# A change to a kernel

A Trainium2 kernel in Tile for eight cores. Each change is traced through the code before it is run; then its result is given, and at the end why.

## The inputs

From the reference program:

~~~python
D_MODEL = 1024
BATCH = 1
SEQ = 512
DEPTH = 1
GRID_W = 64
CTX_LEN = 256
CONV_W = 1024
CONV_K = 3
N_HEADS = 16
HEAD_DIM = 64
ATTN_W = N_HEADS * HEAD_DIM
WIN_ROWS_MAX = 8
WIN_COLS = 16
ROPE_BASE = 10000.0
EPS = 1e-6
N_BRANCH = 2
IN_SIZES = [CONV_W] * 4 + [ATTN_W] * 4 + [D_MODEL] * N_BRANCH
IN_COLS = sum(IN_SIZES)
K_OFF = 4 * CONV_W + ATTN_W
V_END = 4 * CONV_W + 3 * ATTN_W
kernel_name = "hybrid_gated_conv_neighbourhood_attn_block"
_drawn_inputs = setup_float32
def setup_float32(seed: int = 0) -> dict:
    key = jax.random.key(0)
    ks = jax.random.split(key, 16)
    f32 = jnp.float32
    nrm = lambda k, shape, s: jax.random.normal(k, shape, f32) * s
    return {
        "x": nrm(ks[0], (BATCH, SEQ, D_MODEL), 1.0),
        "c": nrm(ks[1], (BATCH, D_MODEL), 1.0),
        "ctx": nrm(ks[2], (BATCH, CTX_LEN, D_MODEL), 1.0),
        "c_ctx": nrm(ks[3], (D_MODEL,), 1.0),
        "w_mod": nrm(ks[4], (DEPTH, D_MODEL, 3 * D_MODEL), D_MODEL ** -0.5),
        "b_mod": nrm(ks[5], (DEPTH, 3 * D_MODEL), 0.02),
        "pre_g": 1.0 + nrm(ks[6], (DEPTH, D_MODEL), 0.05),
        "post_g": 1.0 + nrm(ks[7], (DEPTH, D_MODEL), 0.05),
        "w_in": nrm(ks[8], (DEPTH, D_MODEL, IN_COLS), D_MODEL ** -0.5),
        "conv_w": nrm(ks[9], (DEPTH, CONV_K, CONV_W), CONV_K ** -0.5),
        "conv_b": nrm(ks[10], (DEPTH, CONV_W), 0.02),
        "rpb": nrm(ks[11], (DEPTH, N_HEADS, 2 * WIN_ROWS_MAX - 1, 2 * WIN_COLS - 1), 0.1),
        "w_out_conv": nrm(ks[12], (DEPTH, CONV_W, D_MODEL), CONV_W ** -0.5),
        "w_out_attn": nrm(ks[13], (DEPTH, ATTN_W, D_MODEL), ATTN_W ** -0.5),
        "w_o": nrm(ks[14], (DEPTH, D_MODEL, D_MODEL), D_MODEL ** -0.5),
    }
def setup_float32(seed=0):
    import zlib
    import numpy as np
    out = dict(_drawn_inputs(seed))
    spreads = {}
    factors = {'conv_b': 8.0, 'rpb': 8.0}
    for name, (base, spread) in spreads.items():
        noise = np.random.default_rng([zlib.crc32(name.encode()), seed]).standard_normal(out[name].shape)
        drawn = base * np.exp(spread * noise) if base else spread * noise
        out[name] = __import__('jax').numpy.asarray(drawn.astype(out[name].dtype))
    for name, factor in factors.items():
        out[name] = (out[name] * factor).astype(out[name].dtype)
    return out
def setup_inputs():
    return {k: jnp.asarray(v).astype(jnp.bfloat16) for k, v in setup_float32(0).items()}
~~~

## The kernel

This version passes the check below.

~~~python
import numpy as np
import concourse.bass as bass
from concourse import mybir
AL = ("core_a", "core_b", "hbm")
BF = mybir.dt.bfloat16
F32 = mybir.dt.float32
ACTF = mybir.ActivationFunctionType
ALU = mybir.AluOpType
AX = mybir.AxisListType
NEG = -1.0e30
def input_shard_spec():
    return {
        "w_mod": (None, None, AL),
        "b_mod": (None, AL),
        "conv_w": (None, None, AL),
        "conv_b": (None, AL),
        "rpb": (None, AL, None, None),
    }
def _const_tables():
    import ml_dtypes
    ident = np.eye(128, dtype=np.float32)
    rot = np.zeros((128, 128), np.float32)
    for h in range(2):
        for q in range(2):
            o = h * 64 + q * 32
            for i in range(16):
                rot[o + 16 + i, o + i] = -1.0
                rot[o + i, o + 16 + i] = 1.0
    gg, rr, jj = np.meshgrid(np.arange(8), np.arange(8), np.arange(8), indexing="ij")
    t = (rr * 64 + gg * 8 + jj).reshape(-1)
    inv = 10000.0 ** (-np.arange(0, 32, 2, dtype=np.float32) / 32)
    ar = (t // 64).astype(np.float32)[:, None] * inv
    ac = (t % 64).astype(np.float32)[:, None] * inv
    ang = np.concatenate([ar, ar, ac, ac], axis=-1).T
    ang = np.concatenate([ang, ang], axis=0)
    cs = np.concatenate([ident, rot], axis=1)
    trig = np.concatenate([np.cos(ang), np.sin(ang)], axis=1)
    mask = np.full((2, 8, 8, 3, 32), NEG, np.float32)
    for ty, i in enumerate((0, 1, 3)):
        for m in range(16):
            c = 16 * i + m
            s = min(max(c - 8, 0), 48)
            for x in range(32):
                kc = 16 * i - 8 + x
                if 0 <= kc < 64 and s <= kc < s + 16:
                    mask[m // 8, :, m % 8, ty, x] = 0.0
    mask = mask.reshape(128, 96)
    sel = np.zeros((16, 8, 2, 8, 8), np.float32)
    for r in range(8):
        for m in range(16):
            sel[15 - m, r, m // 8, r, m % 8] = 1.0
    sel = sel.reshape(16, 1024)
    pair = np.zeros((128, 128), np.float32)
    for i in range(128):
        pair[i, i] = 1.0
        pair[i, (i + 64) % 128] = 1.0
    b = ml_dtypes.bfloat16
    return cs.astype(b), trig.astype(b), mask.astype(b), sel.astype(b), pair
def kernel(tc, ins, outs):
    nc = tc.nc
    out = outs[0]
    G = [list(range(8))]
    cs_np, trig_np, mask_np, sel_np, pair_np = _const_tables()
    cs_d = nc.inline_tensor(cs_np, name="c_cs")
    trig_d = nc.inline_tensor(trig_np, name="c_trig")
    mask_d = nc.inline_tensor(mask_np, name="c_mask")
    sel_d = nc.inline_tensor(sel_np, name="c_sel")
    pair_d = nc.inline_tensor(pair_np, name="c_pair")
    mm = nc.tensor.matmul
    from contextlib import ExitStack
    with ExitStack() as es:
        P = es.enter_context(tc.sbuf_pool(name="persist", bufs=1))
        W = es.enter_context(tc.sbuf_pool(name="work", bufs=2))
        PS = es.enter_context(tc.psum_pool(name="ps", bufs=2))
        ET = mybir.EngineType
        es.enter_context(tc.manual_schedule(engines={ET.PE, ET.Activation, ET.DVE, ET.Pool, ET.SP}))
        def acc():
            return PS.tile([128, 512], F32, name="acc", tag="acc", bufs=2)
        def sbank(shape=(128, 512), dt=F32):
            return PS.tile(list(shape), dt, name="s", tag="s", bufs=4)
        mod = P.tile([128, 8, 6], F32, name="mod")
        uar = P.tile([128, 8, 64], BF, name="uar")
        gr = P.tile([128, 8, 2, 64], BF, name="gr")
        ubr = P.tile([128, 8, 64], BF, name="ubr")
        fin = P.tile([128, 2, 8, 256], BF, name="fin")
        cc = es.enter_context(tc.collective(replica_groups=G, shared_outs=[mod[:], uar[:], gr[:], ubr[:], fin[:]], sems=6))
        sems = list(cc.sems)
        def exchange(dst, src, **pattern):
            r0 = sems.pop(0)
            inc = cc.remote_dma_broadcast_einops(dst, src, remote_sem=r0, **pattern)
            cc.wait_inc(r0, inc, acquire=[dst])
        packa = P.tile([16, 128], BF, name="packa")
        packc = P.tile([4, 128], BF, name="packc")
        pack = P.tile([11, 128], BF, name="pack")
        cs = P.tile([128, 2, 128], BF, name="cs")
        ident, rot = cs[:, 0, :], cs[:, 1, :]
        xs = P.tile([128, 6, 1024], BF, name="xs")
        xg = ins["x"][0].rearrange("(r t j) c -> t r j c", r=8, t=4)
        cr = ins["ctx"][0].rearrange("(t p) c -> t p c", p=128)
        wm = P.tile([128, 8, 384], BF, name="wm")
        wmr = ins["w_mod"][0].rearrange("(k p) c -> p k c", p=128)
        def load_x(t):
            nc.sync.dma_start(out=xs[:, t, :], in_=xg[t])
        wv = ins["w_in"][0].rearrange("(k p) (j c) -> p k j c", p=128, j=10)
        wt = {}
        late_loads = []
        def load_w(j):
            wt[j] = P.tile([128, 8, 128], BF, name=f"w{j}")
            return nc.sync.dma_start(out=wt[j][:], in_=wv[:, :, j, bass.ds(pid * 128, 128)])
        nc.scalar.dma_start(out=packa[0:8, :], in_=ins["c"][0, :].rearrange("(k p) -> k p", p=128))
        nc.scalar.dma_start(out=packa[8:16, :], in_=ins["c_ctx"][:].rearrange("(k p) -> k p", p=128))
        nc.scalar.dma_start(out=pack[8:11, :], in_=ins["b_mod"][0, :].rearrange("(k p) -> k p", p=128))
        nc.scalar.dma_start(out=pack[0:8, :], in_=ins["pre_g"][0, :].rearrange("(k p) -> k p", p=128))
        nc.gpsimd.dma_start(out=cs[:], in_=cs_d[:].rearrange("p (a b) -> p a b", a=2))
        for t in range(4):
            load_x(t)
        nc.sync.dma_start(out=wm[:, 0:4, :], in_=wmr[:, 0:4, :])
        nc.sync.dma_start(out=wm[:, 4:8, :], in_=wmr[:, 4:8, :])
        pid = nc.sync.partition_id()
        load_w(5)
        late_loads.append(load_w(4))
        T = P.tile([16, 30, 32], BF, name="T")
        nc.vector.memset(T[:], 0.0)
        wz = P.tile([128, 512], BF, name="wz")
        nc.vector.memset(wz[:], 0.0)
        r_ = ins["rpb"][0]
        src = bass.AP(tensor=r_.tensor, offset=0, ap=[[1, 8], [31, 30], [1, 24]])
        nc.gpsimd.dma_start(out=T[0:8, :, 8:32], in_=src)
        nc.gpsimd.dma_start(out=T[8:16, :, 0:24], in_=src)
        sel = P.tile([16, 8, 128], BF, name="sel")
        nc.gpsimd.dma_start(out=sel[:], in_=sel_d[:].rearrange("p (a b) -> p a b", a=8))
        nc.gpsimd.dma_start(out=packc[0:3, :], in_=ins["conv_w"][0])
        nc.gpsimd.dma_start(out=packc[3:4, :], in_=ins["conv_b"][:])
        mask = P.tile([128, 3, 32], BF, name="mask")
        nc.gpsimd.dma_start(out=mask[:], in_=mask_d[:].rearrange("p (a c) -> p a c", a=3))
        trig = P.tile([128, 2, 512], BF, name="trig")
        d = nc.sync.dma_start(out=trig[:], in_=trig_d[:].rearrange("p (a b) -> p a b", a=2))
        late_loads.append(d)
        cosT, sinT = trig[:, 0, :], trig[:, 1, :]
        load_w(6)
        nc.sync.dma_start(out=xs[:, 4, :], in_=cr[0])
        nc.sync.dma_start(out=xs[:, 5, :], in_=cr[1])
        for j in (7, 1, 2, 3, 0):
            load_w(j)
        wg = P.tile([128, 8, 256], BF, name="wg")
        gv = ins["w_in"][0].rearrange("(k p) c -> p k c", p=128)
        nc.sync.dma_start(out=wg[:], in_=gv[:, :, bass.ds(pid * 256 + 8192, 256)])
        pair = P.tile([128, 128], F32, name="pair")
        nc.sync.dma_start(out=pair[:], in_=pair_d[:])
        wo = {}
        for nm in ("w_out_conv", "w_out_attn", "w_o"):
            wo[nm] = P.tile([128, 8, 1024], BF, name=nm)
            src = ins[nm][0].rearrange("(k p) c -> p k c", p=128)
            for q in range(2):
                nc.sync.dma_start(out=wo[nm][:, 4 * q : 4 * q + 4, :], in_=src[:, 4 * q : 4 * q + 4, :])
        xo = P.tile([128, 512], BF, name="xo")
        pg = P.tile([128, 512], BF, name="pg")
        for h in range(2):
            nc.sync.dma_start(out=xo[64 * h : 64 * h + 64, :], in_=ins["x"][0, bass.ds(pid * 64, 64), 512 * h : 512 * h + 512])
            nc.sync.dma_start(out=pg[64 * h : 64 * h + 64, :], in_=ins["post_g"][0:1, 512 * h : 512 * h + 512].to_broadcast([64, 512]))
        mhalf = P.tile([128, 8], F32, name="mhalf")
        nc.vector.memset(mhalf[:], -0.5)
        SYNC = mybir.DependencyInfo(mybir.DependencyClass.Sync, mybir.DependencyReason.DATA)
        NOSYNC = mybir.DependencyInfo(mybir.DependencyClass.NoSync, mybir.DependencyReason.DATA)
        def after(op, *prev):
            for p_ in prev:
                tc.add_manual_dep(op.ins, p_.ins.name, NOSYNC, reason="order")
        wps = acc()
        def warm(n):
            for _ in range(n):
                mm(wps[:], wz[:, 0:128], wz[:], start=True, stop=True)
        hT = P.tile([128, 8, 768], BF, name="hT")
        junk = P.tile([128, 1024], BF, name="junk")
        junk2 = P.tile([128, 1024], BF, name="junk2")
        def square(dst, t, eng):
            if eng == "a":
                nc.scalar.activation(junk[:], xs[:, t, :], ACTF.Square, scale=1.0 / 32.0, accum_out=dst)
            else:
                nc.vector.scalar_tensor_tensor(junk2[:], xs[:, t, :], 1.0 / 1024.0, xs[:, t, :], op0=ALU.mult, op1=ALU.mult, accum_out=dst)
        def rstd(ssq):
            se = W.tile([128, 2], F32, name="se", bufs=3)
            nc.vector.tensor_scalar(se[:], ssq[:], 1e-6, None, op0=ALU.add)
            rs = W.tile([128, 2], F32, name="rs", bufs=3)
            return rs, nc.gpsimd.tensor_tensor(rs[:], se[:], mhalf[:, 0:2], op=ALU.pow)
        def normed(t, rs):
            xn = W.tile([128, 1024], BF, name="xn", bufs=4)
            nc.vector.tensor_scalar(xn[:], xs[:, t, :], rs, None, op0=ALU.mult)
            return xn
        warm(7)
        pk_ps = PS.tile([128, 32], BF, name="pk_ps", tag="o", bufs=1)
        nc.tensor.transpose(pk_ps[:, 0:16], packa[:], ident[0:16, 0:16])
        cola = P.tile([128, 16], F32, name="cola")
        nc.vector.tensor_copy(cola[:], pk_ps[:, 0:16])
        ssq0 = W.tile([128, 2], F32, name="ssq", bufs=3)
        ssq1 = W.tile([128, 2], F32, name="ssq", bufs=3)
        square(ssq0[:, 0:1], 0, "a")
        square(ssq0[:, 1:2], 1, "v")
        tc0 = W.tile([128, 16], F32, name="tc0")
        nc.scalar.activation(tc0[:], cola[:], ACTF.Tanh, scale=0.5)
        square(ssq1[:, 0:1], 2, "a")
        square(ssq1[:, 1:2], 3, "a")
        silu2 = P.tile([128, 16], BF, name="silu2")
        nc.vector.scalar_tensor_tensor(silu2[:], tc0[:], 1.0, cola[:], op0=ALU.add, op1=ALU.mult)
        rs0, _ = rstd(ssq0)
        warm(7)
        pb_ps = PS.tile([128, 16], BF, name="pb_ps", tag="o", bufs=1)
        nc.tensor.transpose(pb_ps[:, 0:11], pack[:], ident[0:11, 0:11])
        cols = P.tile([128, 11], F32, name="cols")
        nc.vector.tensor_copy(cols[:], pb_ps[:, 0:11])
        bps = []
        def bias_mm(h):
            bp = acc()[:, 0:256].rearrange("p (a b) -> p a b", a=8)
            for r in range(8):
                mm(bp, sel[:, r, :], T[:, 15 * h + 7 - r : 15 * h + 15 - r, :], start=(r == 0), stop=(r == 7))
            bps.append(bp)
        xt_ps = [sbank((128, 2, 512), BF) for i in range(4)]
        def x_tr(t, xn):
            for k in range(8):
                dst = xt_ps[k // 2][:, k % 2, 128 * t : 128 * t + 128].rearrange("p (g r j) -> p r g j", g=2, r=8)
                nc.tensor.transpose(dst, xn[:, 128 * k : 128 * k + 128], ident)
        xn0, xn1 = normed(0, rs0[:, 0:1]), normed(1, rs0[:, 1:2])
        bias_mm(0)
        x_tr(0, xn0)
        sl = silu2[:].rearrange("p (t k) -> p k t", t=2)
        mod_ps = PS.tile([128, 3, 2], F32, name="mod_ps", tag="o", bufs=1)
        for j in range(3):
            for k in range(8):
                mod_mm = mm(mod_ps[:, j, :], wm[:, k, 128 * j : 128 * j + 128], sl[:, k, :], start=(k == 0), stop=(k == 7))
        rs1, pow1 = rstd(ssq1)
        modl = P.tile([128, 3, 2], F32, name="modl")
        dm = nc.vector.scalar_tensor_tensor(modl[:], mod_ps[:], 0.5, cols[:, 8:11].unsqueeze(2).to_broadcast([128, 3, 2]), op0=ALU.mult, op1=ALU.add)
        for d in late_loads:
            tc.add_manual_dep(d.ins, dm.ins.name, SYNC, reason="keep the queues short for the exchange")
        exchange(mod[:], modl[:].rearrange("p a b -> p (a b)"), repeat="R p f -> S p R f")
        modv = mod[:].rearrange("p r (j t) -> p (r j) t", t=2)
        x_tr(1, xn1)
        xn2, xn3 = normed(2, rs1[:, 0:1]), normed(3, rs1[:, 1:2])
        bias_mm(1)
        brs = []
        for h in range(2):
            braw = W.tile([128, 4, 8, 8], BF, name="braw")
            nc.scalar.copy(braw[:], bps[h].rearrange("p r (g j) -> p g r j", g=4))
            brs.append(braw)
        bias = P.tile([128, 2, 3, 4, 64], BF, name="bias")
        for h in range(2):
            for ty in range(3):
                mk = mask[:, ty, :].rearrange("p (g o j) -> p g o j", g=4, o=1).to_broadcast([128, 4, 8, 8])
                nc.gpsimd.tensor_tensor(bias[:, h, ty].rearrange("p g (r j) -> p g r j", r=8), brs[h][:], mk, op=ALU.add)
        x_tr(2, xn2)
        x_tr(3, xn3)
        pc_ps = PS.tile([128, 8], BF, name="pc_ps", tag="o", bufs=1)
        nc.tensor.transpose(pc_ps[:, 0:4], packc[:], ident[0:4, 0:4])
        cwh = P.tile([128, 4], F32, name="cwh")
        nc.vector.tensor_scalar(cwh[:], pc_ps[:, 0:4], 0.5, None, op0=ALU.mult)
        sfac = P.tile([128, 2, 8], F32, name="sfac")
        for t in range(2):
            nc.vector.scalar_tensor_tensor(sfac[:, t, :], modv[:, 8:16, t], 1.0, cols[:, 0:8], op0=ALU.add, op1=ALU.mult)
        def modulate(a, b, t, srcs):
            for k in range(8):
                if k in (1, 4, 6):
                    nc.scalar.activation(hT[:, k, a:b], srcs[k], ACTF.Identity, scale=sfac[:, t, k : k + 1], bias=modv[:, k, t : t + 1])
                else:
                    nc.vector.tensor_scalar(hT[:, k, a:b], srcs[k], sfac[:, t, k : k + 1], modv[:, k, t : t + 1], op0=ALU.mult, op1=ALU.add)
        modulate(0, 512, 0, [xt_ps[k // 2][:, k % 2, :] for k in range(8)])
        def proj(j):
            a = acc()
            for k in range(8):
                mm(a[:], wt[j][:, k, :], hT[:, k, 0:512], start=(k == 0), stop=(k == 7))
            return a
        kT = P.tile([128, 512], BF, name="kT")
        qT = P.tile([128, 512], BF, name="qT")
        ka, qa = acc(), acc()
        for k in range(8):
            for a, j in ((ka, 5), (qa, 4)):
                mm(a[:], wt[j][:, k, :], hT[:, k, 0:512], start=(k == 0), stop=(k == 7))
        lins = []
        for a, sc in ((ka, 1.0), (qa, 0.125)):
            lin = W.tile([128, 512], BF, name="lin")
            nc.scalar.mul(lin[:], a[:], sc)
            lins.append(lin)
        def rot_mm(lin):
            rp = sbank()
            mm(rp[:], rot, lin[:], start=True, stop=True)
            return rp
        def rope(dst, lin, rp):
            t1 = W.tile([128, 512], BF, name="t1")
            nc.vector.tensor_mul(t1[:], lin[:], cosT)
            t2 = W.tile([128, 512], BF, name="t2")
            nc.vector.tensor_mul(t2[:], rp[:], sinT)
            nc.vector.tensor_add(dst[:], t1[:], t2[:])
        vv = P.tile([128, 6, 128], BF, name="vv")
        va = acc()
        def v_blk(blk):
            for k in range(8):
                mm(va[:, 128 * blk : 128 * blk + 128], hT[:, k, 128 * blk - 64 : 128 * blk + 64], wt[6][:, k, :], start=(k == 0), stop=(k == 7))
        v_blk(1)
        v_blk(2)
        rpk = rot_mm(lins[0])
        rope(kT, lins[0], rpk)
        v_blk(3)
        rpq = rot_mm(lins[1])
        rope(qT, lins[1], rpq)
        for k in range(8):
            for e, g in ((0, 7), (64, 0)):
                mm(va[e : e + 64, 0:128], hT[:, k, 64 * g : 64 * g + 64], wt[6][:, k, :], start=(k == 0), stop=(k == 7))
        ssqc = W.tile([128, 2], F32, name="ssq", bufs=3)
        square(ssqc[:, 0:1], 4, "a")
        nc.scalar.mul(vv[:, 0:4, :].rearrange("p b c -> p (b c)"), va[:], 0.5)
        square(ssqc[:, 1:2], 5, "a")
        szb = P.tile([128, 512], BF, name="szb")
        zb = proj(7)
        rsc, _ = rstd(ssqc)
        xn4, xn5 = normed(4, rsc[:, 0:1]), normed(5, rsc[:, 1:2])
        ct_ps = [sbank((128, 4, 256), BF) for i in range(2)]
        cg = acc()
        def cg_mm(ks):
            for k in ks:
                mm(cg[:], wt[1][:, k, :], hT[:, k, 0:512], start=(k == 0), stop=(k == 7))
        cg_mm(range(0, 4))
        for t, xn in ((4, xn4), (5, xn5)):
            for k in range(8):
                nc.tensor.transpose(ct_ps[k // 4][:, k % 4, 128 * (t - 4) : 128 * (t - 4) + 128], xn[:, 128 * k : 128 * k + 128], ident)
        tz = W.tile([128, 512], BF, name="tz")
        nc.scalar.activation(tz[:], zb[:], ACTF.Tanh, scale=0.5)
        nc.vector.scalar_tensor_tensor(szb[:], tz[:], 1.0, zb[:], op0=ALU.add, op1=ALU.mult)
        modulate(512, 768, 1, [ct_ps[k // 4][:, k % 4, :] for k in range(8)])
        cg_mm(range(4, 8))
        ca = acc()
        for k in range(8):
            mm(ca[:, 0:256], wt[5][:, k, :], hT[:, k, 512:768], start=(k == 0), stop=(k == 7))
        kcT = P.tile([128, 256], BF, name="kcT")
        for blk in range(2):
            for k in range(8):
                mm(ca[:, 256 + 128 * blk : 384 + 128 * blk], hT[:, k, 512 + 128 * blk : 640 + 128 * blk], wt[6][:, k, :], start=(k == 0), stop=(k == 7))
        nc.scalar.copy(kcT[:], ca[:, 0:256])
        nc.vector.tensor_scalar(vv[:, 4:6, :].rearrange("p b c -> p (b c)"), ca[:, 256:512], 0.5, None, op0=ALU.mult)
        cgs = W.tile([128, 512], BF, name="cgs")
        nc.scalar.copy(cgs[:], cg[:])
        ub = P.tile([128, 512], BF, name="ub")
        ubv = ub[:].rearrange("p (r g j) -> p r g j", r=8, g=8)
        gv3 = lambda a: a.rearrange("p (g r j) -> p g r j", g=8, r=8)
        nat = lambda a: a.rearrange("p (r g j) -> p g r j", g=8, r=8)
        edge_p = {}
        for i in (0, 3):
            for h in range(2):
                e = P.tile([128, 512], BF, name=f"ep{i}{h}")
                nc.gpsimd.memset(e[:, 0:64] if i == 0 else e[:, 448:512], 0.0)
                edge_p[i, h] = e
        hs = [slice(64 * h, 64 * h + 64) for h in range(2)]
        class Tile_:
            def __init__(s, i):
                s.i = i
                s.g0, s.g1 = max(2 * i - 1, 0), min(2 * i + 3, 8)
                s.nw = 64 * (s.g1 - s.g0)
                s.ty = (0, 1, 1, 2)[i]
                s.wlo = {0: 64, 3: 256}.get(i, 0)
                s.clo = 0 if i == 3 else 256
                s.lo, s.hi = min(s.wlo, s.clo), max(s.wlo + s.nw, s.clo + 256)
                s.vblk = [(0, 1, 4, 5), (1, 2, 4, 5), (2, 3, 4, 5), (4, 5, 3, 0)][i]
                s.q = slice(128 * i, 128 * i + 128)
            def scores(s):
                gk = 1 if s.i == 0 else 0
                s.S = [sbank() for _ in range(2)]
                w = slice(s.wlo, s.wlo + s.nw)
                for h in range(2):
                    mm(s.S[h][:, w], ident, bias[:, h, s.ty].rearrange("p a b -> p (a b)")[:, 64 * gk : 64 * gk + s.nw], start=True, stop=False)
                for h in range(2):
                    mm(s.S[h][:, w], qT[hs[h], s.q], kT[hs[h], 64 * s.g0 : 64 * s.g1], start=False, stop=True)
                for h in range(2):
                    mm(s.S[h][:, s.clo : s.clo + 256], qT[hs[h], s.q], kcT[hs[h], :], start=True, stop=True)
                s.p, s.sm = [], []
                for h in range(2):
                    nmx = W.tile([128, 1], F32, name="nmx", bufs=4)
                    nc.vector.tensor_reduce(nmx[:], s.S[h][:, s.lo : s.hi], axis=AX.X, op=ALU.max, negate=True)
                    p = W.tile([128, 512], BF, name="p", bufs=4)
                    sm = W.tile([128, 1], F32, name="sm", bufs=4)
                    nc.scalar.activation(p[:, s.lo : s.hi], s.S[h][:, s.lo : s.hi], ACTF.Exp, bias=nmx[:], accum_out=sm[:])
                    s.p.append(p)
                    s.sm.append(sm)
            def normalise(s):
                s.pn = []
                for h in range(2):
                    rc = W.tile([128, 1], F32, name="rc", bufs=4)
                    nc.vector.reciprocal(rc[:], s.sm[h][:])
                    pn = edge_p.get((s.i, h)) or W.tile([128, 512], BF, name="pn", bufs=4)
                    nc.vector.tensor_scalar(pn[:, s.lo : s.hi], s.p[h][:, s.lo : s.hi], rc[:], None, op0=ALU.mult)
                    s.pn.append(pn)
            def flip(s):
                s.tp = PS.tile([128, 2, 4, 128], BF, name="tp", tag="tp", bufs=1)
                s.pt = W.tile([128, 2, 4, 128], BF, name="pt", bufs=2)
                for h in range(2):
                    for b in range(4):
                        nc.tensor.transpose(s.tp[:, h, b, :], s.pn[h][:, 128 * b : 128 * b + 128], ident)
                nc.vector.tensor_copy(s.pt[:, 0], s.tp[:, 0])
                nc.scalar.copy(s.pt[:, 1], s.tp[:, 1])
            def values(s):
                o = PS.tile([128, 128], F32, name="o", tag="o", bufs=1)
                for b, vb in enumerate(s.vblk):
                    for h in range(2):
                        mm(o[hs[h], :], vv[:, vb, hs[h]], s.pt[:, h, b, :], start=(b == 0), stop=(b == 3))
                i = s.i
                nc.vector.tensor_mul(ubv[:, :, 2 * i : 2 * i + 2].rearrange("p r g j -> p g r j"), o[:].rearrange("p (g r j) -> p g r j", g=2, r=8), szb[:, s.q].rearrange("p (g r j) -> p g r j", g=2, r=8))
        u = P.tile([128, 514], BF, name="u")
        nc.gpsimd.memset(u[:, 0:1], 0.0)
        nc.gpsimd.memset(u[:, 513:514], 0.0)
        gs = P.tile([128, 8, 2, 64], BF, name="gs")
        def gate_piece(t):
            ga = acc()
            for k in range(8):
                mm(ga[:], wg[:, k, 128 * t : 128 * t + 128], hT[:, k, 0:512], start=(k == 0), stop=(k == 7))
            gt_ = W.tile([128, 512], F32, name="gt_")
            nc.scalar.activation(gt_[:], ga[:], ACTF.Tanh, scale=0.5)
            nc.gpsimd.tensor_scalar(gs[:, :, t, :].rearrange("p s (g j) -> p g s j", g=8), gv3(gt_[:]), 0.5, 0.5, op0=ALU.mult, op1=ALU.add)
        def a2a(dst, src):
            exchange(dst, src, rearrange="R p S f -> S p R f")
        q_ = [Tile_(i) for i in range(4)]
        q_[0].scores()
        xi = proj(2)
        q_[0].normalise()
        q_[1].scores()
        nc.vector.tensor_mul(nat(u[:, 1:513]), gv3(xi[:]), gv3(cgs[:]))
        q_[0].flip()
        za = proj(3)
        q_[1].normalise()
        q_[0].values()
        q_[2].scores()
        ta = W.tile([128, 512], BF, name="ta")
        nc.scalar.activation(ta[:], za[:], ACTF.Tanh, scale=0.5)
        sza = W.tile([128, 512], BF, name="sza")
        nc.vector.scalar_tensor_tensor(sza[:], ta[:], 1.0, za[:], op0=ALU.add, op1=ALU.mult)
        q_[1].flip()
        cv0 = W.tile([128, 512], F32, name="cv0")
        nc.gpsimd.tensor_scalar(cv0[:], u[:, 0:512], cwh[:, 0:1], cwh[:, 3:4], op0=ALU.mult, op1=ALU.add)
        bg = proj(0)
        q_[2].normalise()
        q_[1].values()
        q_[3].scores()
        bz = W.tile([128, 512], BF, name="bz")
        nc.vector.tensor_mul(nat(bz[:]), gv3(bg[:]), gv3(sza[:]))
        q_[2].flip()
        gate_piece(0)
        q_[3].normalise()
        q_[2].values()
        cv1 = W.tile([128, 512], F32, name="cv1")
        nc.vector.scalar_tensor_tensor(cv1[:], u[:, 1:513], cwh[:, 1:2], cv0[:], op0=ALU.mult, op1=ALU.add)
        q_[3].flip()
        gate_piece(1)
        cv2 = W.tile([128, 512], F32, name="cv2")
        nc.vector.scalar_tensor_tensor(cv2[:], u[:, 2:514], cwh[:, 2:3], cv1[:], op0=ALU.mult, op1=ALU.add)
        ua = P.tile([128, 512], BF, name="ua")
        nc.vector.tensor_mul(ua[:], cv2[:], bz[:])
        a2a(uar[:], ua[:].rearrange("p (s f) -> p s f", s=8))
        q_[3].values()
        a2a(gr[:].rearrange("p a b c -> p a (b c)"), gs[:].rearrange("p a b c -> p a (b c)"))
        a2a(ubr[:], ub[:].rearrange("p (s f) -> p s f", s=8))
        gm = acc()
        gtb = P.tile([128, 8], BF, name="gtb")
        nc.vector.tensor_copy(gtb[:], modv[:, 16:24, 0])
        for b in range(4):
            for hf in range(2):
                mm(gm[64 * hf : 64 * hf + 64, 128 * b : 128 * b + 128], gtb[:, 4 * hf + b : 4 * hf + b + 1].to_broadcast([128, 64]), ident, start=True, stop=True)
        gp = P.tile([128, 512], BF, name="gp")
        nc.vector.tensor_mul(gp[:], gm[:], pg[:])
        def rows_mm(w, u_):
            a = acc()
            for ob in range(8):
                for cb in range(8):
                    mm(a[:, 64 * ob : 64 * ob + 64], w[:, cb, 128 * ob : 128 * ob + 128], u_[:, cb, :], start=(cb == 0), stop=(cb == 7))
            return a
        ya = rows_mm(wo["w_out_conv"], uar)
        m1 = P.tile([128, 512], F32, name="m1")
        nc.vector.tensor_mul(m1[:], ya[:], gr[:, 0:4].rearrange("p a b c -> p (a b c)"))
        mg = P.tile([128, 8, 64], BF, name="mg")
        for hf in range(2):
            yb = sbank((128, 256))
            for ob in range(4):
                for cb in range(8):
                    mm(yb[:, 64 * ob : 64 * ob + 64], wo["w_out_attn"][:, cb, 128 * (4 * hf + ob) : 128 * (4 * hf + ob) + 128], ubr[:, cb, :], start=(cb == 0), stop=(cb == 7))
            m2 = W.tile([128, 256], F32, name="m2")
            nc.vector.tensor_mul(m2[:], yb[:], gr[:, 4:8].rearrange("p a b c -> p (a b c)")[:, 256 * hf : 256 * hf + 256])
            nc.vector.tensor_add(mg[:, 4 * hf : 4 * hf + 4].rearrange("p a b -> p (a b)"), m1[:, 256 * hf : 256 * hf + 256], m2[:])
        y = acc()
        for k in range(8):
            for hf in range(2):
                mm(y[64 * hf : 64 * hf + 64, :], mg[:, k, :], wo["w_o"][:, k, 512 * hf : 512 * hf + 512], start=(k == 0), stop=(k == 7))
        ssq = P.tile([128, 1], F32, name="ssqy")
        nc.scalar.activation(junk[:, 0:512], y[:], ACTF.Square, scale=1.0 / 32.0, accum_out=ssq[:])
        yg = P.tile([128, 512], F32, name="yg")
        nc.vector.tensor_mul(yg[:], y[:], gp[:])
        sp = PS.tile([128, 1], F32, name="sp", tag="o", bufs=1)
        mm(sp[:], pair[:], ssq[:], start=True, stop=True)
        se = P.tile([128, 1], F32, name="sey")
        nc.vector.tensor_scalar(se[:], sp[:], 1e-6, None, op0=ALU.add)
        rs = P.tile([128, 1], F32, name="rsy")
        nc.gpsimd.tensor_tensor(rs[:], se[:], mhalf[:, 0:1], op=ALU.pow)
        ot = P.tile([128, 512], BF, name="ot")
        for q in range(2):
            cq = slice(256 * q, 256 * q + 256)
            nc.vector.scalar_tensor_tensor(ot[:, cq], yg[:, cq], rs[:], xo[:, cq], op0=ALU.mult, op1=ALU.add)
        ov = out[0].rearrange("(a p) c -> p a c", p=64)
        for q in range(2):
            exchange(fin[:, q], ot[:, 256 * q : 256 * q + 256], repeat="R p f -> S p R f")
        for q in range(2):
            for hf in range(2):
                nc.sync.dma_start(out=ov[:, :, 512 * hf + 256 * q : 512 * hf + 256 * q + 256], in_=fin[64 * hf : 64 * hf + 64, q])
~~~

## The check

Each version is built for the chip and then run in the instruction-level simulator with its race detector on. The run must end, and the outputs must be finite and agree with the reference within bounds. A version can fail by a data race, a semaphore race, a deadlock, NaN or inf, wrong values, a read of memory that it has not written, or a refusal by the build. The simulator fills memory that was never written with NaN and refuses most reads of bytes that still belong to an earlier tile. Tile gives a tile its slot at its first write; tiles of one tag take their slots in the order in which the code first writes them, while other ready work may be reordered; a deadlock over slots is found when the kernel is built.

## Change 1, to the kernel above

~~~diff
--- before.py
+++ after.py
@@ -52,8 +52,7 @@
     sel = sel.reshape(16, 1024)
     pair = np.zeros((128, 128), np.float32)
     for i in range(128):
-        pair[i, i] = 1.0
-        pair[i, (i + 64) % 128] = 1.0
+        pair[i, i % 32 :: 32] = 1.0
     b = ml_dtypes.bfloat16
     return cs.astype(b), trig.astype(b), mask.astype(b), sel.astype(b), pair
 def kernel(tc, ins, outs):
@@ -81,9 +80,9 @@
         mod = P.tile([128, 8, 6], F32, name="mod")
         uar = P.tile([128, 8, 64], BF, name="uar")
         gr = P.tile([128, 8, 2, 64], BF, name="gr")
-        ubr = P.tile([128, 8, 64], BF, name="ubr")
+        ubr = P.tile([128, 2, 8, 32], BF, name="ubr")
         fin = P.tile([128, 2, 8, 256], BF, name="fin")
-        cc = es.enter_context(tc.collective(replica_groups=G, shared_outs=[mod[:], uar[:], gr[:], ubr[:], fin[:]], sems=6))
+        cc = es.enter_context(tc.collective(replica_groups=G, shared_outs=[mod[:], uar[:], gr[:], ubr[:], fin[:]], sems=7))
         sems = list(cc.sems)
         def exchange(dst, src, **pattern):
             r0 = sems.pop(0)
@@ -112,10 +111,11 @@
         nc.scalar.dma_start(out=pack[8:11, :], in_=ins["b_mod"][0, :].rearrange("(k p) -> k p", p=128))
         nc.scalar.dma_start(out=pack[0:8, :], in_=ins["pre_g"][0, :].rearrange("(k p) -> k p", p=128))
         nc.gpsimd.dma_start(out=cs[:], in_=cs_d[:].rearrange("p (a b) -> p a b", a=2))
-        for t in range(4):
+        for t in range(3):
             load_x(t)
         nc.sync.dma_start(out=wm[:, 0:4, :], in_=wmr[:, 0:4, :])
         nc.sync.dma_start(out=wm[:, 4:8, :], in_=wmr[:, 4:8, :])
+        load_x(3)
         pid = nc.sync.partition_id()
         load_w(5)
         late_loads.append(load_w(4))
@@ -134,12 +134,11 @@
         mask = P.tile([128, 3, 32], BF, name="mask")
         nc.gpsimd.dma_start(out=mask[:], in_=mask_d[:].rearrange("p (a c) -> p a c", a=3))
         trig = P.tile([128, 2, 512], BF, name="trig")
-        d = nc.sync.dma_start(out=trig[:], in_=trig_d[:].rearrange("p (a b) -> p a b", a=2))
-        late_loads.append(d)
         cosT, sinT = trig[:, 0, :], trig[:, 1, :]
-        load_w(6)
         nc.sync.dma_start(out=xs[:, 4, :], in_=cr[0])
         nc.sync.dma_start(out=xs[:, 5, :], in_=cr[1])
+        nc.sync.dma_start(out=trig[:], in_=trig_d[:].rearrange("p (a b) -> p a b", a=2))
+        load_w(6)
         for j in (7, 1, 2, 3, 0):
             load_w(j)
         wg = P.tile([128, 8, 256], BF, name="wg")
@@ -153,11 +152,12 @@
             src = ins[nm][0].rearrange("(k p) c -> p k c", p=128)
             for q in range(2):
                 nc.sync.dma_start(out=wo[nm][:, 4 * q : 4 * q + 4, :], in_=src[:, 4 * q : 4 * q + 4, :])
-        xo = P.tile([128, 512], BF, name="xo")
-        pg = P.tile([128, 512], BF, name="pg")
-        for h in range(2):
-            nc.sync.dma_start(out=xo[64 * h : 64 * h + 64, :], in_=ins["x"][0, bass.ds(pid * 64, 64), 512 * h : 512 * h + 512])
-            nc.sync.dma_start(out=pg[64 * h : 64 * h + 64, :], in_=ins["post_g"][0:1, 512 * h : 512 * h + 512].to_broadcast([64, 512]))
+        xo = P.tile([128, 2, 256], BF, name="xo")
+        pg = P.tile([128, 256], BF, name="pg")
+        for ph in range(2):
+            nc.sync.dma_start(out=xo[:, ph, :], in_=ins["x"][0, bass.ds(pid * 64 + 32 * ph, 32), :].rearrange("t (q c) -> q t c", q=4))
+        pgs = ins["post_g"][0]
+        nc.sync.dma_start(out=pg[:], in_=bass.AP(tensor=pgs.tensor, offset=0, ap=[[256, 4], [0, 32], [1, 256]]))
         mhalf = P.tile([128, 8], F32, name="mhalf")
         nc.vector.memset(mhalf[:], -0.5)
         SYNC = mybir.DependencyInfo(mybir.DependencyClass.Sync, mybir.DependencyReason.DATA)
@@ -235,6 +235,8 @@
         modv = mod[:].rearrange("p r (j t) -> p (r j) t", t=2)
         x_tr(1, xn1)
         xn2, xn3 = normed(2, rs1[:, 0:1]), normed(3, rs1[:, 1:2])
+        x_tr(2, xn2)
+        x_tr(3, xn3)
         bias_mm(1)
         brs = []
         for h in range(2):
@@ -246,22 +248,21 @@
             for ty in range(3):
                 mk = mask[:, ty, :].rearrange("p (g o j) -> p g o j", g=4, o=1).to_broadcast([128, 4, 8, 8])
                 nc.gpsimd.tensor_tensor(bias[:, h, ty].rearrange("p g (r j) -> p g r j", r=8), brs[h][:], mk, op=ALU.add)
-        x_tr(2, xn2)
-        x_tr(3, xn3)
+        sfac = P.tile([128, 2, 8], F32, name="sfac")
+        for t in range(2):
+            nc.vector.scalar_tensor_tensor(sfac[:, t, :], modv[:, 8:16, t], 1.0, cols[:, 0:8], op0=ALU.add, op1=ALU.mult)
+        def modulate(a, b, t, srcs, plan):
+            for k, e in plan:
+                if e == "a":
+                    nc.scalar.activation(hT[:, k, a:b], srcs[k], ACTF.Identity, scale=sfac[:, t, k : k + 1], bias=modv[:, k, t : t + 1])
+                else:
+                    nc.vector.tensor_scalar(hT[:, k, a:b], srcs[k], sfac[:, t, k : k + 1], modv[:, k, t : t + 1], op0=ALU.mult, op1=ALU.add)
+        K_ORDER = (0, 2, 1, 4, 3, 5, 6, 7)
+        modulate(0, 512, 0, [xt_ps[k // 2][:, k % 2, :] for k in range(8)], [(k, "a" if k in (2, 3, 6) else "v") for k in K_ORDER])
         pc_ps = PS.tile([128, 8], BF, name="pc_ps", tag="o", bufs=1)
         nc.tensor.transpose(pc_ps[:, 0:4], packc[:], ident[0:4, 0:4])
         cwh = P.tile([128, 4], F32, name="cwh")
         nc.vector.tensor_scalar(cwh[:], pc_ps[:, 0:4], 0.5, None, op0=ALU.mult)
-        sfac = P.tile([128, 2, 8], F32, name="sfac")
-        for t in range(2):
-            nc.vector.scalar_tensor_tensor(sfac[:, t, :], modv[:, 8:16, t], 1.0, cols[:, 0:8], op0=ALU.add, op1=ALU.mult)
-        def modulate(a, b, t, srcs):
-            for k in range(8):
-                if k in (1, 4, 6):
-                    nc.scalar.activation(hT[:, k, a:b], srcs[k], ACTF.Identity, scale=sfac[:, t, k : k + 1], bias=modv[:, k, t : t + 1])
-                else:
-                    nc.vector.tensor_scalar(hT[:, k, a:b], srcs[k], sfac[:, t, k : k + 1], modv[:, k, t : t + 1], op0=ALU.mult, op1=ALU.add)
-        modulate(0, 512, 0, [xt_ps[k // 2][:, k % 2, :] for k in range(8)])
         def proj(j):
             a = acc()
             for k in range(8):
@@ -270,9 +271,18 @@
         kT = P.tile([128, 512], BF, name="kT")
         qT = P.tile([128, 512], BF, name="qT")
         ka, qa = acc(), acc()
-        for k in range(8):
+        for n, k in enumerate(K_ORDER):
             for a, j in ((ka, 5), (qa, 4)):
-                mm(a[:], wt[j][:, k, :], hT[:, k, 0:512], start=(k == 0), stop=(k == 7))
+                mm(a[:], wt[j][:, k, :], hT[:, k, 0:512], start=(n == 0), stop=(n == 7))
+        ssqc = W.tile([128, 2], F32, name="ssq", bufs=3)
+        square(ssqc[:, 0:1], 4, "a")
+        square(ssqc[:, 1:2], 5, "a")
+        rsc, _ = rstd(ssqc)
+        xn4, xn5 = normed(4, rsc[:, 0:1]), normed(5, rsc[:, 1:2])
+        ct_ps = [sbank((128, 4, 256), BF) for i in range(2)]
+        def ctx_tr(t, xn):
+            for k in range(8):
+                nc.tensor.transpose(ct_ps[k // 4][:, k % 4, 128 * (t - 4) : 128 * (t - 4) + 128], xn[:, 128 * k : 128 * k + 128], ident)
         lins = []
         for a, sc in ((ka, 1.0), (qa, 0.125)):
             lin = W.tile([128, 512], BF, name="lin")
@@ -289,7 +299,7 @@
             nc.vector.tensor_mul(t2[:], rp[:], sinT)
             nc.vector.tensor_add(dst[:], t1[:], t2[:])
         vv = P.tile([128, 6, 128], BF, name="vv")
-        va = acc()
+        va = sbank()
         def v_blk(blk):
             for k in range(8):
                 mm(va[:, 128 * blk : 128 * blk + 128], hT[:, k, 128 * blk - 64 : 128 * blk + 64], wt[6][:, k, :], start=(k == 0), stop=(k == 7))
@@ -297,47 +307,32 @@
         v_blk(2)
         rpk = rot_mm(lins[0])
         rope(kT, lins[0], rpk)
+        ctx_tr(4, xn4)
         v_blk(3)
         rpq = rot_mm(lins[1])
         rope(qT, lins[1], rpq)
+        ctx_tr(5, xn5)
         for k in range(8):
             for e, g in ((0, 7), (64, 0)):
                 mm(va[e : e + 64, 0:128], hT[:, k, 64 * g : 64 * g + 64], wt[6][:, k, :], start=(k == 0), stop=(k == 7))
-        ssqc = W.tile([128, 2], F32, name="ssq", bufs=3)
-        square(ssqc[:, 0:1], 4, "a")
         nc.scalar.mul(vv[:, 0:4, :].rearrange("p b c -> p (b c)"), va[:], 0.5)
-        square(ssqc[:, 1:2], 5, "a")
+        modulate(512, 768, 1, [ct_ps[k // 4][:, k % 4, :] for k in range(8)], [(k, "a" if k in (4, 5, 6) else "v") for k in (0, 4, 1, 2, 5, 3, 6, 7)])
         szb = P.tile([128, 512], BF, name="szb")
         zb = proj(7)
-        rsc, _ = rstd(ssqc)
-        xn4, xn5 = normed(4, rsc[:, 0:1]), normed(5, rsc[:, 1:2])
-        ct_ps = [sbank((128, 4, 256), BF) for i in range(2)]
-        cg = acc()
-        def cg_mm(ks):
-            for k in ks:
-                mm(cg[:], wt[1][:, k, :], hT[:, k, 0:512], start=(k == 0), stop=(k == 7))
-        cg_mm(range(0, 4))
-        for t, xn in ((4, xn4), (5, xn5)):
-            for k in range(8):
-                nc.tensor.transpose(ct_ps[k // 4][:, k % 4, 128 * (t - 4) : 128 * (t - 4) + 128], xn[:, 128 * k : 128 * k + 128], ident)
         tz = W.tile([128, 512], BF, name="tz")
         nc.scalar.activation(tz[:], zb[:], ACTF.Tanh, scale=0.5)
-        nc.vector.scalar_tensor_tensor(szb[:], tz[:], 1.0, zb[:], op0=ALU.add, op1=ALU.mult)
-        modulate(512, 768, 1, [ct_ps[k // 4][:, k % 4, :] for k in range(8)])
-        cg_mm(range(4, 8))
         ca = acc()
-        for k in range(8):
-            mm(ca[:, 0:256], wt[5][:, k, :], hT[:, k, 512:768], start=(k == 0), stop=(k == 7))
+        for n, k in enumerate((0, 4, 1, 2, 5, 3, 6, 7)):
+            mm(ca[:, 0:256], wt[5][:, k, :], hT[:, k, 512:768], start=(n == 0), stop=(n == 7))
         kcT = P.tile([128, 256], BF, name="kcT")
         for blk in range(2):
             for k in range(8):
                 mm(ca[:, 256 + 128 * blk : 384 + 128 * blk], hT[:, k, 512 + 128 * blk : 640 + 128 * blk], wt[6][:, k, :], start=(k == 0), stop=(k == 7))
+        nc.vector.scalar_tensor_tensor(szb[:], tz[:], 1.0, zb[:], op0=ALU.add, op1=ALU.mult)
         nc.scalar.copy(kcT[:], ca[:, 0:256])
-        nc.vector.tensor_scalar(vv[:, 4:6, :].rearrange("p b c -> p (b c)"), ca[:, 256:512], 0.5, None, op0=ALU.mult)
-        cgs = W.tile([128, 512], BF, name="cgs")
-        nc.scalar.copy(cgs[:], cg[:])
-        ub = P.tile([128, 512], BF, name="ub")
-        ubv = ub[:].rearrange("p (r g j) -> p r g j", r=8, g=8)
+        nc.scalar.mul(vv[:, 4:6, :].rearrange("p b c -> p (b c)"), ca[:, 256:512], 0.5)
+        ub = P.tile([128, 2, 8, 32], BF, name="ub")
+        ubv = ub[:].rearrange("p a r (g j) -> p a r g j", g=4)
         gv3 = lambda a: a.rearrange("p (g r j) -> p g r j", g=8, r=8)
         nat = lambda a: a.rearrange("p (r g j) -> p g r j", g=8, r=8)
         edge_p = {}
@@ -398,8 +393,8 @@
                 for b, vb in enumerate(s.vblk):
                     for h in range(2):
                         mm(o[hs[h], :], vv[:, vb, hs[h]], s.pt[:, h, b, :], start=(b == 0), stop=(b == 3))
-                i = s.i
-                nc.vector.tensor_mul(ubv[:, :, 2 * i : 2 * i + 2].rearrange("p r g j -> p g r j"), o[:].rearrange("p (g r j) -> p g r j", g=2, r=8), szb[:, s.q].rearrange("p (g r j) -> p g r j", g=2, r=8))
+                ph, g = s.i // 2, 2 * (s.i % 2)
+                nc.vector.tensor_mul(ubv[:, ph, :, g : g + 2].rearrange("p r g j -> p g r j"), o[:].rearrange("p (g r j) -> p g r j", g=2, r=8), szb[:, s.q].rearrange("p (g r j) -> p g r j", g=2, r=8))
         u = P.tile([128, 514], BF, name="u")
         nc.gpsimd.memset(u[:, 0:1], 0.0)
         nc.gpsimd.memset(u[:, 513:514], 0.0)
@@ -415,91 +410,98 @@
             exchange(dst, src, rearrange="R p S f -> S p R f")
         q_ = [Tile_(i) for i in range(4)]
         q_[0].scores()
-        xi = proj(2)
+        cg = proj(1)
+        cgs = W.tile([128, 512], BF, name="cgs")
+        nc.scalar.copy(cgs[:], cg[:])
         q_[0].normalise()
         q_[1].scores()
+        xi = proj(2)
+        q_[0].flip()
         nc.vector.tensor_mul(nat(u[:, 1:513]), gv3(xi[:]), gv3(cgs[:]))
-        q_[0].flip()
+        cv0 = W.tile([128, 512], F32, name="cv0")
+        nc.gpsimd.tensor_scalar(cv0[:], u[:, 0:512], cwh[:, 0:1], cwh[:, 3:4], op0=ALU.mult, op1=ALU.add)
+        cv1 = W.tile([128, 512], F32, name="cv1")
+        nc.gpsimd.scalar_tensor_tensor(cv1[:], u[:, 1:513], cwh[:, 1:2], cv0[:], op0=ALU.mult, op1=ALU.add)
+        cv2 = W.tile([128, 512], F32, name="cv2")
+        nc.gpsimd.scalar_tensor_tensor(cv2[:], u[:, 2:514], cwh[:, 2:3], cv1[:], op0=ALU.mult, op1=ALU.add)
         za = proj(3)
         q_[1].normalise()
         q_[0].values()
         q_[2].scores()
         ta = W.tile([128, 512], BF, name="ta")
         nc.scalar.activation(ta[:], za[:], ACTF.Tanh, scale=0.5)
+        q_[1].flip()
         sza = W.tile([128, 512], BF, name="sza")
         nc.vector.scalar_tensor_tensor(sza[:], ta[:], 1.0, za[:], op0=ALU.add, op1=ALU.mult)
-        q_[1].flip()
-        cv0 = W.tile([128, 512], F32, name="cv0")
-        nc.gpsimd.tensor_scalar(cv0[:], u[:, 0:512], cwh[:, 0:1], cwh[:, 3:4], op0=ALU.mult, op1=ALU.add)
         bg = proj(0)
+        q_[1].values()
+        a2a(ubr[:, 0], ub[:, 0])
         q_[2].normalise()
-        q_[1].values()
         q_[3].scores()
         bz = W.tile([128, 512], BF, name="bz")
         nc.vector.tensor_mul(nat(bz[:]), gv3(bg[:]), gv3(sza[:]))
         q_[2].flip()
+        ua = P.tile([128, 512], BF, name="ua")
+        nc.vector.tensor_mul(ua[:], cv2[:], bz[:])
+        a2a(uar[:], ua[:].rearrange("p (s f) -> p s f", s=8))
         gate_piece(0)
         q_[3].normalise()
         q_[2].values()
-        cv1 = W.tile([128, 512], F32, name="cv1")
-        nc.vector.scalar_tensor_tensor(cv1[:], u[:, 1:513], cwh[:, 1:2], cv0[:], op0=ALU.mult, op1=ALU.add)
+        gate_piece(1)
+        a2a(gr[:].rearrange("p a b c -> p a (b c)"), gs[:].rearrange("p a b c -> p a (b c)"))
         q_[3].flip()
-        gate_piece(1)
-        cv2 = W.tile([128, 512], F32, name="cv2")
-        nc.vector.scalar_tensor_tensor(cv2[:], u[:, 2:514], cwh[:, 2:3], cv1[:], op0=ALU.mult, op1=ALU.add)
-        ua = P.tile([128, 512], BF, name="ua")
-        nc.vector.tensor_mul(ua[:], cv2[:], bz[:])
-        a2a(uar[:], ua[:].rearrange("p (s f) -> p s f", s=8))
+        ya = acc()
+        for ob in range(8):
+            for cb in range(8):
+                mm(ya[:, 64 * ob : 64 * ob + 64], wo["w_out_conv"][:, cb, 128 * ob : 128 * ob + 128], uar[:, cb, :], start=(cb == 0), stop=(cb == 7))
         q_[3].values()
-        a2a(gr[:].rearrange("p a b c -> p a (b c)"), gs[:].rearrange("p a b c -> p a (b c)"))
-        a2a(ubr[:], ub[:].rearrange("p (s f) -> p s f", s=8))
-        gm = acc()
+        a2a(ubr[:, 1], ub[:, 1])
+        m1 = P.tile([128, 8, 64], BF, name="m1")
+        nc.vector.tensor_mul(m1[:], ya[:].rearrange("p (a b) -> p a b", a=8), gr[:, 0:4].rearrange("p a b c -> p (a b) c"))
+        gm = sbank((128, 256))
         gtb = P.tile([128, 8], BF, name="gtb")
         nc.vector.tensor_copy(gtb[:], modv[:, 16:24, 0])
-        for b in range(4):
-            for hf in range(2):
-                mm(gm[64 * hf : 64 * hf + 64, 128 * b : 128 * b + 128], gtb[:, 4 * hf + b : 4 * hf + b + 1].to_broadcast([128, 64]), ident, start=True, stop=True)
-        gp = P.tile([128, 512], BF, name="gp")
+        for b in range(2):
+            for q in range(4):
+                mm(gm[32 * q : 32 * q + 32, 128 * b : 128 * b + 128], gtb[:, 2 * q + b : 2 * q + b + 1].to_broadcast([128, 32]), ident, start=True, stop=True)
+        gp = P.tile([128, 256], BF, name="gp")
         nc.vector.tensor_mul(gp[:], gm[:], pg[:])
-        def rows_mm(w, u_):
-            a = acc()
+        mg = P.tile([128, 2, 8, 32], BF, name="mg")
+        yo = [None, None]
+        ov = out[0].rearrange("(a h p) (q c) -> h q p a c", h=2, p=32, q=4)
+        def y_b(ph):
+            yb = acc()[:, 0:256].rearrange("p (a b) -> p a b", a=8)
             for ob in range(8):
                 for cb in range(8):
-                    mm(a[:, 64 * ob : 64 * ob + 64], w[:, cb, 128 * ob : 128 * ob + 128], u_[:, cb, :], start=(cb == 0), stop=(cb == 7))
-            return a
-        ya = rows_mm(wo["w_out_conv"], uar)
-        m1 = P.tile([128, 512], F32, name="m1")
-        nc.vector.tensor_mul(m1[:], ya[:], gr[:, 0:4].rearrange("p a b c -> p (a b c)"))
-        mg = P.tile([128, 8, 64], BF, name="mg")
-        for hf in range(2):
-            yb = sbank((128, 256))
-            for ob in range(4):
-                for cb in range(8):
-                    mm(yb[:, 64 * ob : 64 * ob + 64], wo["w_out_attn"][:, cb, 128 * (4 * hf + ob) : 128 * (4 * hf + ob) + 128], ubr[:, cb, :], start=(cb == 0), stop=(cb == 7))
-            m2 = W.tile([128, 256], F32, name="m2")
-            nc.vector.tensor_mul(m2[:], yb[:], gr[:, 4:8].rearrange("p a b c -> p (a b c)")[:, 256 * hf : 256 * hf + 256])
-            nc.vector.tensor_add(mg[:, 4 * hf : 4 * hf + 4].rearrange("p a b -> p (a b)"), m1[:, 256 * hf : 256 * hf + 256], m2[:])
-        y = acc()
-        for k in range(8):
-            for hf in range(2):
-                mm(y[64 * hf : 64 * hf + 64, :], mg[:, k, :], wo["w_o"][:, k, 512 * hf : 512 * hf + 512], start=(k == 0), stop=(k == 7))
-        ssq = P.tile([128, 1], F32, name="ssqy")
-        nc.scalar.activation(junk[:, 0:512], y[:], ACTF.Square, scale=1.0 / 32.0, accum_out=ssq[:])
-        yg = P.tile([128, 512], F32, name="yg")
-        nc.vector.tensor_mul(yg[:], y[:], gp[:])
-        sp = PS.tile([128, 1], F32, name="sp", tag="o", bufs=1)
-        mm(sp[:], pair[:], ssq[:], start=True, stop=True)
-        se = P.tile([128, 1], F32, name="sey")
-        nc.vector.tensor_scalar(se[:], sp[:], 1e-6, None, op0=ALU.add)
-        rs = P.tile([128, 1], F32, name="rsy")
-        nc.gpsimd.tensor_tensor(rs[:], se[:], mhalf[:, 0:1], op=ALU.pow)
-        ot = P.tile([128, 512], BF, name="ot")
-        for q in range(2):
-            cq = slice(256 * q, 256 * q + 256)
-            nc.vector.scalar_tensor_tensor(ot[:, cq], yg[:, cq], rs[:], xo[:, cq], op0=ALU.mult, op1=ALU.add)
-        ov = out[0].rearrange("(a p) c -> p a c", p=64)
-        for q in range(2):
-            exchange(fin[:, q], ot[:, 256 * q : 256 * q + 256], repeat="R p f -> S p R f")
-        for q in range(2):
-            for hf in range(2):
-                nc.sync.dma_start(out=ov[:, :, 512 * hf + 256 * q : 512 * hf + 256 * q + 256], in_=fin[64 * hf : 64 * hf + 64, q])
+                    mm(yb[:, ob, :], wo["w_out_attn"][:, cb, 128 * ob : 128 * ob + 128], ubr[:, ph, cb, :], start=(cb == 0), stop=(cb == 7))
+            m2 = W.tile([128, 8, 32], BF, name="m2")
+            nc.vector.tensor_mul(m2[:], yb, gr[:, 4:8].rearrange("p a b c -> p (a b) c")[:, :, 32 * ph : 32 * ph + 32])
+            nc.vector.tensor_add(mg[:, ph], m1[:, :, 32 * ph : 32 * ph + 32], m2[:])
+        def w_o(ph):
+            yo[ph] = sbank((128, 256))
+            for k in range(8):
+                for q in range(4):
+                    mm(yo[ph][32 * q : 32 * q + 32, :], mg[:, ph, k, :], wo["w_o"][:, k, 256 * q : 256 * q + 256], start=(k == 0), stop=(k == 7))
+        def finish(ph):
+            y = yo[ph]
+            ssq = W.tile([128, 1], F32, name="ssqy")
+            nc.scalar.activation(junk[:, 0:256], y[:], ACTF.Square, scale=1.0 / 32.0, accum_out=ssq[:])
+            sp = PS.tile([128, 1], F32, name="sp", tag="o", bufs=1)
+            mm(sp[:], pair[:], ssq[:], start=True, stop=True)
+            yg = W.tile([128, 256], F32, name="yg")
+            nc.vector.tensor_mul(yg[:], y[:], gp[:])
+            se = W.tile([128, 1], F32, name="sey")
+            nc.vector.tensor_scalar(se[:], sp[:], 1e-6, None, op0=ALU.add)
+            rs = W.tile([128, 1], F32, name="rsy")
+            nc.gpsimd.tensor_tensor(rs[:], se[:], mhalf[:, 0:1], op=ALU.pow)
+            ot = P.tile([128, 256], BF, name=f"ot{ph}")
+            nc.vector.scalar_tensor_tensor(ot[:], yg[:], rs[:], xo[:, ph, :], op0=ALU.mult, op1=ALU.add)
+            exchange(fin[:, ph], ot[:], repeat="R p f -> S p R f")
+            for q in range(4):
+                nc.sync.dma_start(out=ov[ph, q], in_=fin[32 * q : 32 * q + 32, ph])
+        y_b(0)
+        y_b(1)
+        w_o(0)
+        w_o(1)
+        finish(0)
+        finish(1)
~~~

### Trace

1. The hunks, in order.
 - `pair` becomes a stride-32 sum.
 - `ubr` becomes [128,2,8,32], and `sems` goes from 6 to 7.
 - `load_x(3)` moves behind `wm`. `trig` leaves `late_loads` and moves, with `load_w(6)`, behind the context rows.
 - `xo` becomes [128,2,256] and `pg` [128,256], each loaded through a three-dimensional source.
 - `x_tr(2)` and `x_tr(3)` move ahead of `bias_mm(1)`. `sfac` and `modulate` (now with a plan) move ahead of `pc_ps`.
 - ka/qa use `K_ORDER`. The context squares, norms and transposes move earlier. `va` moves from tag acc to tag s.
 - `cg` becomes one projection after the first scores. `ub` becomes [128,2,8,32].
 - The convolution chain moves to Pool, and the sends move.
 - The tail is split into two 32-token halves, with outputs at partitions 0, 32, 64 and 96.

2. Semaphores. `exchange` pops once each for `mod`, `ubr[:, 0]`, `uar`, `gr`, `ubr[:, 1]`, `fin[:, 0]` and `fin[:, 1]`. That is 7 pops against `sems=7`, with one semaphore per transfer and disjoint destinations. It closes.

3. SP loads. `load_w(4)` waits for `dm`, so later SP loads queue behind it. Does `dm` need one of them? DVE reaches `dm` after `rstd(ssq1)`, which needs xs[3]; `load_x(3)` precedes `load_w(4)`. `wm`, `packa` and `pack` precede it or are on another queue. `trig` is first read in `rope`, long after `dm`. No cycle.

4. Loads with unequal dims. `xo[:, ph, :]` is [128,256], and its source "t (q c) -> q t c" is [4,32,256]. Both have 32768 elements. In row-major order, partition 32q+t receives token 32ph+t, columns 256q onward. `pg` reads 256q + c with a zero step over 32 tokens. Does the DMA need equal dims? On DMA engines, the Trainium skill takes the slowest dim of each pattern separately and mentions copies with sides split differently. A repeating source is allowed. The SBUF side names partitions in dim 0 only, as that page warns it must. Whether the builder's shape comparison accepts this is not in the printed lines, so some risk remains.

5. Tag acc, two slots A and B, in first-write order:
 - wps A, bp0 B, bp1 A, ka B, qa A, zb B, ca A, cg B, xi A, za B, bg A, ga0 B, ga1 A, ya B, yb0 A, yb1 B.
 - ka waits for bp0's ACT copy, and qa for bp1's. Both copies come before modulation, as does PE's `bias_mm(1)`.
 - cg waits for tz and szb. DVE reaches szb after context modulation, whose transposes PE issues before cg.
 - xi waits for ca's two ACT copies; za for `cgs`; bg for the multiply into `u`; ga0 for `ta` and `sza`; ga1 for `bz`; yb1 for `m1`.
 - Each reader stands on its engine before anything dependent on the new tile.

6. Tag s, four slots. `ct_ps` is called early, but its slot comes at first write. The order is xt 0-3, va, rpk, ct0, ct1, rpq, S00, S01, S10, S11. The four xt tiles are released by modulation 0.
 - rpq needs one of va, rpk, ct0, ct1. rpk ends at `rope(kT, ...)`'s t2, which DVE issues before any qT work.
 - Does that rope wait on PE work behind rpq? It needs rpk, lins[0] and `trig` only. No.
 - S00 and S01 take what va (ACT mul) and rpq leave. The next pair takes the context banks after modulation. Later scores use banks freed by earlier Exp reads. gm, yo0 and yo1 follow.

7. Tags o and tp have one slot each. pc_ps follows mod_ps, which `dm` frees. o0 to o3 are each freed by the multiply in `values`, and sp0 by `se` before sp1. Each tp is freed by one DVE and one ACT copy. The PSUM sum is 2+4+1+1 = 8 banks.

8. Engine cycles around the context. ACT runs modulate, squares 4 and 5, the lins, the vv mul, context modulate, tz. DVE runs modulate, cwh, se, xn4, xn5, ropes, context modulate, szb. Pool runs the bias adds, then the pow.
 - cwh needs the packc transpose, which PE issues after `bias_mm(1)`; for its slot that needs only freed wps.
 - xn4 reuses xn0's slot, released by `x_tr(0)`. No cycle.

9. Accumulation. `K_ORDER` is a permutation with start at n=0 and stop at n=7; the context order likewise. `va` closes blocks 1, 2 and 3 before the edge groups start on separate partition halves, hence separate quadrants. The Trainium skill's PSUM page says `first_mm` clears bits and keeps data, so finished columns stay.

10. Pool. cv1 and cv2 are `nc.gpsimd.scalar_tensor_tensor` over u, cwh and cv, all in SBUF, so no PSUM rule is touched. Pool access to a preceding Pool result keeps partition p to p, hence the same core. The printed tensor_scalar uses the same pointer scalars. The Trainium skill does not say whether Pool accepts this two-operator form; a residual risk. `ua` reads cv2 after the last Pool write, and the u edges are memset earlier.

11. Attention halves. Tile 0 writes ph 0, groups 0-1; tile 1 ph 0, groups 2-3; tile 3 ph 1, groups 2-3. `a2a(ubr[:, 0], ub[:, 0])` stands after `q_[1].values()`, and the second after `q_[3].values()`. Natural column 16i+8g+j falls in half i//2, correct. Both sides are [128,8,32].

12. Cross-core cycle? PE runs `ya` before `q_[3].values()`, so it waits for uar before ubr half 1 exists. A peer's uar needs only cv2 and bz, both before that point, and gr needs the two gates. Every send precedes the waits it could feed, in the same order on every core. If a wait blocks its issuing engine, the previous peers' sends are already upstream.

13. Tail values. `m1` pairs ob with (a b) of gr, as the flat form did, and `m2` slices 32ph. `yo[ph][32 * q : ...]` holds token t and columns 256q. Squares scaled by 1/32 give sums over 1024 after `pair` adds the four partitions i%32+32q. gm index 2q+b gives feature 256q+128b+n, matching `pg`. `ov` "(a h p) (q c)" is token 64a+32h+p; `ov[ph, q]` is [32,8,256], equal to `fin[32q:32q+32, ph]`.

14. Outputs at partition 96. Four groups interleave over k in one bank. Is that unsafe? They lie in four different quadrants, so each start clears only its own. The TensorE page allows column tile starts at 0/32/64/96. The two gm groups of one quadrant close in turn.

15. Space. m1, m2 and yg shrink or hold, gp and pg halve, and xo and ub stay the same size. No new pressure.

16. Weighing. No fault follows from the printed lines. The riskiest access is rpq's slot in tag s, closed by DVE's t2 multiply in the kT rope ahead of all qT work. The remaining doubts are build acceptance of the [4,32,256] sources and of Pool's scalar_tensor_tensor. The forecast is a pass.

Verdict before the run: it passes the check (chance of passing: 72 in 100).

### Result

The version was refused by the build.

~~~text
ValueError: I-595: Engine Pool is invalid for TensorScalarPtr instruction. Must be DVE. A scalar_tensor_tensor runs only on the Vector engine (DVE), and the compiler refuses the program. Use nc.vector.scalar_tensor_tensor
~~~

## Trying a fix

The message refuses a scalar_tensor_tensor placed on Pool: only DVE may run it. Steps 10 and 16 left that as a doubt and still forecast a pass. The change added two such calls, nc.gpsimd.scalar_tensor_tensor writing cv1 and cv2; before it both used nc.vector. The other printed scalar_tensor_tensor calls are already on nc.vector, and cv0 is a tensor_scalar, which the passing kernel already ran on Pool. The message does not say which of the two it met, but its rule covers both, so both need DVE. The repair changes the engine only: both calls keep the change's early position, after cv0 and before za, and u, cwh, cv0 and cv1 still feed them. Splitting each into two Pool operations would need extra tiles.

~~~diff
--- before.py
+++ after.py
@@ -422,7 +422,7 @@
         nc.gpsimd.tensor_scalar(cv0[:], u[:, 0:512], cwh[:, 0:1], cwh[:, 3:4], op0=ALU.mult, op1=ALU.add)
         cv1 = W.tile([128, 512], F32, name="cv1")
-        nc.gpsimd.scalar_tensor_tensor(cv1[:], u[:, 1:513], cwh[:, 1:2], cv0[:], op0=ALU.mult, op1=ALU.add)
+        nc.vector.scalar_tensor_tensor(cv1[:], u[:, 1:513], cwh[:, 1:2], cv0[:], op0=ALU.mult, op1=ALU.add)
         cv2 = W.tile([128, 512], F32, name="cv2")
-        nc.gpsimd.scalar_tensor_tensor(cv2[:], u[:, 2:514], cwh[:, 2:3], cv1[:], op0=ALU.mult, op1=ALU.add)
+        nc.vector.scalar_tensor_tensor(cv2[:], u[:, 2:514], cwh[:, 2:3], cv1[:], op0=ALU.mult, op1=ALU.add)
         za = proj(3)
         q_[1].normalise()
~~~

Both operations now run on the engine the message names. DVE waits there for cv0 on Pool, which needs only u, written earlier on DVE, cwh, and earlier Pool work, so no cycle arises. Tiles and semaphores keep their counts. What the refusal may have hidden is rpq's slot in tag s: it must take rpk's bank while va is still open, and a deadlock there would show at build. A pass is likelier. Chance of passing: 75 in 100.

The patched version passed the check.

The patched version passed, so moving both calls to `nc.vector` cures the refusal; it was not run on a chip. No run tried one call alone, so which of them the message met stays open. The patch gives up the change's move of these two operations to Pool. "would need extra tiles" is false: the product could go into `cv1` and a Pool add of `cv0` be written back in place, and likewise for `cv2`, though no run tried that.

## Why change 1 failed

The deciding rule comes from the build's message: this instruction belongs to the Vector engine, wherever its operands lie. Memory is not the cause, as u, cwh and the cv tiles are all in SBUF, and a pointer scalar on Pool is accepted in the `cv0` line. Before the change, nothing but the choice of engine protected the two lines.

On a chip. The build refuses this version, so no program exists and nothing reaches a chip.

The trace in hindsight. Step 10 stopped short. It named the very instruction and left Pool's acceptance of it as a residual risk; what it settled was that no operand is in PSUM, that each Pool core reads back its own partitions, and that `tensor_scalar` takes pointer scalars of the same kind. None of these bears on whether Pool accepts the instruction. A `tensor_scalar` that passes on Pool is no evidence for an instruction that also reads a second tensor.

The printed code gave a warning: every other `scalar_tensor_tensor`, before and after the change, is on `nc.vector`, while the other `nc.gpsimd` lines are `tensor_scalar`, `tensor_tensor`, memsets and DMAs. That pattern is no proof of a rule, but it should have lowered the chance of 72. Step 16 ranked this doubt below rpq's slot in tag s, and its forecast of a pass was wrong.

The patched version passed with that slot order, and with the [4,32,256] sources that steps 4 and 16 doubted, both unchanged. Neither was a fault.

To carry over. When a change moves an instruction from `nc.vector` to `nc.gpsimd`, check that this exact instruction is allowed on Pool, not just its operands' memory or a simpler relative; `scalar_tensor_tensor` is refused there and has to stay on DVE or be split into `tensor_scalar` and `tensor_tensor`.
